# A change to a kernel

A Trainium2 kernel in Tile. Each change is traced through the code before it is run; then its result is given, and at the end why.

## The inputs

From the reference program:

~~~python
D_MODEL = 1024
BATCH = 1
SEQ = 256
DEPTH = 2
N_A_LAYERS = (DEPTH + 1) // 2
N_B_LAYERS = DEPTH - N_A_LAYERS
GDN_HEADS = 8
GDN_HEAD_DIM = 128
GDN_WIDTH = GDN_HEADS * GDN_HEAD_DIM
GDN_CONV = 4
GDN_CHUNK = 64
NSA_HEADS = 16
NSA_GROUPS = 4
NSA_HPG = NSA_HEADS // NSA_GROUPS
NSA_HEAD_DIM = 64
NSA_WIDTH = NSA_HEADS * NSA_HEAD_DIM
CMP_BLOCK = 32
CMP_STRIDE = 16
CMP_HIDDEN = 2 * NSA_HEAD_DIM
SEL_BLOCK = 64
TOP_N = 16
WINDOW = 512
Q_BLOCK = 128
N_BRANCHES = 3
N_KV_PARTS = 2 * N_BRANCHES
REL_BUCKETS = 32
REL_MAX_DIST = 128
MOE_GROUPS = 4
MOE_EXPERTS_PER_GROUP = 4
MOE_EXPERTS = MOE_GROUPS * MOE_EXPERTS_PER_GROUP
MOE_TOP_K = 2
MOE_HIDDEN = 256
DEEPNORM_ALPHA = (2 * DEPTH) ** 0.25
DEEPNORM_BETA = (8 * DEPTH) ** -0.25
LN_EPS = 1e-5
NORM_EPS = 1e-6
NEG_INF = -1e30
HEAD_DIM = 64
A_Q_HEADS = 8
A_KV_HEADS = 2
WINDOW_2 = 128
B_HEADS = 8
WIN_ROWS = 8
WIN_COLS = 16
QCOLS = 16
KCOLS = QCOLS + WIN_COLS
C_Q_HEADS = 8
C_KV_HEADS = 2
A_Q = A_Q_HEADS * HEAD_DIM
def setup_inputs(seed=0):
    out = dict(first_inputs(seed))
    for name, value in second_inputs(seed + 1).items():
        if name != "x":
            out[name + "_2"] = value
    return out
def setup_inputs(seed=0):
    import zlib
    import numpy as np
    out = dict(_drawn_inputs(seed))
    spreads = {}
    factors = {'gdn_norm_w': 8.0,
     'cmp_k_pos': 8.0,
     'cmp_v_pos': 3.503,
     'ln_mix_g': 2.679,
     'ln_ffn_g': 3.301,
     'moe_b_grp': 5.711,
     'moe_b_rt': 8.0,
     'ffn1_norm_2': 4.687,
     'mix_norm_2': 8.0,
     'sink_a_2': 8.0,
     'rpb_b_2': 4.922,
     'qnorm_c_2': 8.0,
     'knorm_c_2': 8.0,
     'ffn2_norm_2': 4.97,
     'final_norm_2': 2.734}
    for name, (base, spread) in spreads.items():
        noise = np.random.default_rng([zlib.crc32(name.encode()), seed]).standard_normal(out[name].shape)
        drawn = base * np.exp(spread * noise) if base else spread * noise
        out[name] = jnp.asarray(drawn.astype(out[name].dtype))
    for name, factor in factors.items():
        out[name] = (out[name] * factor).astype(out[name].dtype)
    return out
~~~

## The kernel

This version passes the check below. Parts that the changes do not touch are left out, as marked.

~~~python
import math
from contextlib import ExitStack
import numpy as np
import concourse.bass as bass
import concourse.tile as tile
from concourse import mybir
F32 = mybir.dt.float32
F32R = mybir.dt.float32r
I32 = mybir.dt.int32
AF = mybir.ActivationFunctionType
OP = mybir.AluOpType
AX = mybir.AxisListType
PSUM = bass.MemoryType.PSUM
D = 1024
KB = 8
# ... lines 16 to 18 left out
L = 272
# ... lines 20 to 41 left out
class K:
    def __init__(s, nc, tc, I, ctx):
        s.nc, s.tc, s.I = nc, tc, I
# ... lines 45 to 51 left out
        s.ps = pool("ps", 5, space=PSUM)
# ... lines 53 to 68 left out
        s.ones = s.cp.tile([128, 128], F32, name="ones")
# ... lines 70 to 77 left out
    def const(s, name, shape, pool=None, eng=None):
        t = (pool or s.cp).tile(shape, F32, name="c_" + name)
        (eng or s.nc.sync).dma_start(t, s.I[name])
        return t
    def table(s, name):
        s.tc.keep_in_program_order(s.nc.scalar.preload_act_table_set(name))
    def bank(s, big=False):
        return (s.pg if big else s.ps).tile([128, 512], F32, name="bankg" if big else "bank")
# ... lines 86 to 91 left out
        for _, fn in due:
# ... lines 93 to 121 left out
    def fill(s, load=True, most=None):
# ... lines 123 to 125 left out
        while len(s.groups) < min(s.ahead, most or s.ahead) and s.ngroup < s.stops[0]:
            r, back, _ = s.raws.pop(0)
# ... lines 128 to 153 left out
        (wh, wl), (xh, xl) = w, x
        mm = s.nc.tensor.matmul
        mm(out, wh, xh, start=start, stop=False, **k)
        mm(out, wh, xl, start=False, stop=False, **k)
        mm(out, wl, xh, start=False, stop=stop, **k)
    def tile1(s, kbs, x, N, tick=True, mid=False):
        ps = s.bank(True)
# ... lines 161 to 187 left out
        for _ in range(3):
# ... lines 189 to 194 left out
    def split(s, x, h, l, eng=None):
        s.nc.scalar.activation(h, x, AF.Copy)
        s.nc.vector.tensor_sub(l, x, h.bitcast(F32))
    def vec(s, name, kb):
        return s.vecs[:, VEC[name] + kb:VEC[name] + kb + 1]
    def residual_norm(s, tiles_, h, g, b, alpha=ALPHA, meta=None, pairs=False):
        nc = s.nc
        V, A, G, PE = nc.vector, nc.scalar, nc.gpsimd, nc.tensor
        r = h[:, :, :T]
        two = lambda x: x.unsqueeze(1).to_broadcast([128, 2, T])
        pb, pv = s.bank(), s.bank()
# ... lines 206 to 210 left out
        def sums(x, i, last=False):
# ... lines 212 to 215 left out
        def squares(k, w, sq=None):
            sq = s.np.tile([128, 2, T], F32, name="ln_sq", tag="ln_sq", bufs=3)[:, :w] if sq is None else sq
            A.activation(sq, r[:, k:k + w], AF.Square)
            return sq
        def centre(sq=None):
# ... lines 221 to 276 left out
        def stats():
# ... lines 278 to 289 left out
            pr = s.bank()
# ... lines 291 to 296 left out
        with s.tc.block(), s.tc.manual_schedule():
            pr = stats()
        if meta is None:
            xh = s.xp.tile([128, KB, 272], F32R, name="xh", tag="xh")
            xl = s.xp.tile([128, KB, 272], F32R, name="xl", tag="xl")
# ... lines 302 to 323 left out
    def gdn(s):
        nc, I, tc = s.nc, s.I, s.tc
        V, A, G, PE = nc.vector, nc.scalar, nc.gpsimd, nc.tensor
        f4 = lambda t: t.rearrange("p a b -> p (a b)")
        with ExitStack() as ctx:
            one = ctx.enter_context(tc.tile_pool(name="gdn", bufs=1))
            two = ctx.enter_context(tc.tile_pool(name="gdn2", bufs=2))
            s.table("natural_log_exp_and_others")
            h = s.hp.tile([128, KB, 272], F32, name="h")
            xh = s.xp.tile([128, KB, 272], F32R, name="xh", tag="xh")
            xl = s.xp.tile([128, KB, 272], F32R, name="xl", tag="xl")
# ... lines 335 to 356 left out
            X = lambda kb: (xh[:, kb, :T], xl[:, kb, :T])
# ... lines 358 to 432 left out
            def sumsq(x, dst, hd, when):
                sq = two.tile([128, T], F32, name="g_sq", bufs=3)
# ... lines 435 to 452 left out
            def key_a(hd):
                pb = s.bank()
# ... lines 455 to 458 left out
            def key_b(hd):
                kb_ = kbs[hd]
                pk = s.bank()
# ... lines 462 to 543 left out
            def query_a(hd):
                pb = s.bank()
# ... lines 546 to 552 left out
            def query_b(hd):
                pb = s.bank()
# ... lines 555 to 572 left out
            def scan_v(gr, n):
                t, c = divmod(n, 2)
                pr = slice(c * 64, c * 64 + 64)
# ... lines 576 to 587 left out
            def scan_s(gr, n):
                t, c = divmod(n - 1, 2)
                pr = slice(c * 64, c * 64 + 64)
# ... lines 591 to 601 left out
            def scan_o(gr, t):
# ... lines 603 to 613 left out
                sq = q4()
# ... lines 615 to 624 left out
            def out_a(hd):
                pb = s.bank()
# ... lines 627 to 692 left out
    def moe(s, layer, h, xh, xl):
        nc, I, tc = s.nc, s.I, s.tc
        V, A, G, PE = nc.vector, nc.scalar, nc.gpsimd, nc.tensor
# ... lines 696 to 698 left out
        with ExitStack() as ctx:
            one = ctx.enter_context(tc.tile_pool(name="moe%d" % layer, bufs=1))
            two = ctx.enter_context(tc.tile_pool(name="moe2%d" % layer, bufs=2))
            wr = one.tile([128, KB, 20], F32, name="m_wr")
            A.dma_start(wr, I["moe_r"][layer])
            br = one.tile([128, 20], F32, name="m_br")
# ... lines 705 to 710 left out
            X = lambda kb: (xh[:, kb, :T], xl[:, kb, :T])
# ... lines 712 to 733 left out
            def route():
# ... lines 735 to 743 left out
                p2, o2 = first_max(p2_, "e2")
# ... lines 745 to 882 left out
            def selector(e):
                pb = s.bank()
# ... lines 885 to 898 left out
            def down(e):
                py = [s.bank(True), s.bank(True)]
                for f in range(2):
                    wh, wl = s.nb(8)
                    for w in (wh, wl):
                        for b in range(2):
                            PE.matmul(py[b], HDs[e][:, f], w[:, b * 512:b * 512 + 512], start=f == 0 and w is wh,
                                      stop=f == 1 and w is wl)
                gc = gcol[:, e:e + 1]
                yh, yl = (two.tile([128, 2, 512], F32R, name="m_y" + x, tag="m_y" + x, bufs=4) for x in "hl")
                for b in range(2):
                    A.activation(yh[:, b], py[b], AF.Copy, scale=gc)
                    V.scalar_tensor_tensor(yl[:, b], py[b], gc, yh[:, b].bitcast(F32), op0=OP.mult, op1=OP.subtract)
                    Ys[e, b] = yh[:, b], yl[:, b]
            def combine(ps, es, m, start=True, stop=True):
                sl = slice((m % 4) * 128, (m % 4) * 128 + 128)
# ... lines 915 to 930 left out
            def overflowed():
                acc = [s.bank() for _ in range(4)]
                pgt, (pg, pu) = s.bank(), [s.bank(True) for _ in range(2)]
                xs = []
                for part in range(2):
                    xs.append(two.tile([128, KB + 2, T], F32R, name="o_x", tag="m_xg"))
                    for kb in range(KB):
# ... lines 938 to 940 left out
                        A.activation(xs[part][:, kb], pgt[:, :T], AF.Copy)
                ho = [x[:, KB:] for x in xs]
                raw = one.tile([128, 1024], F32, name="o_f", tag="m_oh")
                part = [two.tile([128, 1024], F32R, name="o_w" + x, tag="m_y" + x, bufs=4) for x in "hl"]
                so = one.tile([128, 2, T], F32, name="o_s", tag="m_sg")
                for e in range(1, 16):
                    st = {}
                    def blocks(n):
                        i = st["i"]
                        if i % 8 == 0:
                            b0 = st["base"] + i
                            A.dma_start(raw, s.W[first + b0 // 16][:, (b0 % 16) * 128:(b0 % 16) * 128 + 1024])
                            s.split(raw, *part)
                        st["i"] = i + n
                        sl = slice((i % 8) * 128, (i % 8 + n) * 128)
# ... lines 956 to 960 left out
                    s.split(so, *ho)
                    st.update(i=0, base=MOE_DN[e])
                    for f, m in [(f, m) for f in range(2) for m in range(8)]:
                        s.mm3(acc[m // 2][:, (m % 2) * T:(m % 2 + 1) * T], blocks(1), (ho[0][:, f], ho[1][:, f]),
                              e == 1 and f == 0 and m % 2 == 0, e == 15 and f == 1, skip_group_check=True)
                for m in range(8):
                    V.tensor_add(h[:, m, :T], h[:, m, :T], acc[m // 2][:, (m % 2) * T:(m % 2 + 1) * T])
# ... lines 968 to 977 left out
            s.split(gate, gs[:, :, :, 0], gs[:, :, :, 1])
# ... lines 979 to 983 left out
            s.split(sg, hh, hl)
# ... lines 985 to 1042 left out
    def nsa(s, h, xh, xl):
        nc, I = s.nc, s.I
        V, A, G, PE = nc.vector, nc.scalar, nc.gpsimd, nc.tensor
        X = lambda kb: (xh[:, kb, :T], xl[:, kb, :T])
        with ExitStack() as ctx:
            one = ctx.enter_context(s.tc.tile_pool(name="nsa", bufs=1))
            two = ctx.enter_context(s.tc.tile_pool(name="nsa2", bufs=2))
            pin = s.tc.keep_in_program_order
            TB = one.tile([128, 16, 2, 128], F32, name="n_tb", tag="n_tb")
            A.dma_start(TB, I["t5"])
            caus = s.const("caus", [128, 128], one, A)
            pin(G.tensor_add(TB[:, :, 1], TB[:, :, 1], caus.unsqueeze(1).to_broadcast([128, 16, 128])))
            cb = one.tile([128, 2, 16, 16], F32, name="n_cb")
            A.dma_start(cb, I["t5c"])
            cmask = s.const("cmask", [128, 2, 16], one, A)
            for c in range(2):
                pin(G.tensor_add(cb[:, c], cb[:, c], cmask[:, c].unsqueeze(1).to_broadcast([128, 16, 16])))
            c1 = one.tile([128, 16, 128], F32, name="n_c1", tag="n_c1")
            A.dma_start(c1, I["cmp_k1"])
            c2 = one.tile([128, 16, 128], F32, name="n_c2", tag="n_c2")
            A.dma_start(c2, I["cmp_v1"])
            w2 = s.const("cmp_w2", [128, 2, 64], one, A)
            bdm = s.const("bdm", [128, 8], one, A)
            rv = s.const("rowvalid", [128, 1], one, A)
            wg = s.const("nsa_g", [128, KB, 48], one, A)
            KP = [one.tile([128, 5, 128], F32, name="n_kp%d" % j) for j in range(2)]
            for j in range(2):
                G.memset(KP[j][:, 4], 0.0)
                A.dma_start(KP[j][:, 4, 0:16], I["cmp_pos"][j])
            for m, ps in s.linear(range(4), KB, X, T):
                j, gp = divmod(m, 2)
                for half in range(2):
                    for par in range(2):
# ... lines 1076 to 1079 left out
                        else:
                            A.activation(dst, src, AF.Copy)
            KH = one.tile([128, 2, 2, 2, T], F32R, name="n_kh")
            KL = one.tile([128, 2, 2, T], F32R, name="n_kl")
            KC = one.tile([128, 2, 2, 16], F32, name="n_kc")
            VB = one.tile([128, 2, 8, 64], F32, name="n_vb")
            hid = {}
            HV = slice(0, 64), slice(64, 128)
            def hidden(j):
# ... lines 1089 to 1093 left out
                hb = one.tile([128, 1], F32, name="n_hb%d" % j)
                V.tensor_copy(hb, pc[:, 60:61])
                hd = one.tile([128, 4, 16], F32, name="n_hid%d" % j)
                G.memset(hd, 0.0)
                A.activation(hd[:, :, 0:15], pcv[:, 0:4], AF.Silu, bias=hb)
                hid[j] = hd
            def compressed():
                s.table("exp_and_others")
                pk = s.bank()
                for half in range(2):
                    for to in range(2):
                        PE.matmul(pk[to * 64:to * 64 + 64, half * 32:half * 32 + 32], w2[:, 0], hid[0][:, half:half + 3:2],
                                  start=True, stop=True)
                V.tensor_copy(KC.rearrange("p a b c -> p (a b c)"), pk[:, :64])
                for gp in range(2):
                    hr = one.tile([128, 4, 32], F32, name="n_hr%d" % gp)
                    V.tensor_copy(hr, hid[1][:, 2 * gp:2 * gp + 2].rearrange("p a b -> p (a b)").unsqueeze(1).to_broadcast([128, 4, 32]))
                    pv = s.bank()
                    PE.matmul(pv[:, :64], hr.rearrange("p a b -> p (a b)"), w2[:, 1], start=True, stop=True)
                    V.tensor_mul(VB[:, gp], pv[:, :64].unsqueeze(1).to_broadcast([128, 8, 64]),
                                 bdm.unsqueeze(2).to_broadcast([128, 8, 64]))
# ... lines 1115 to 1129 left out
            for m, ps in s.linear(range(4), KB, X, T):
                br, gp = divmod(m, 2)
                for half in range(2):
                    pr, to = HV[half], HV[1 - half]
                    k = KH[:, half, gp, br]
                    A.activation(k[pr], ps[pr], AF.Copy)
                    V.tensor_copy(k[to], k[pr])
                    V.tensor_sub(KL[pr, gp, br], ps[pr], k[pr].bitcast(F32))
            Qs = [one.tile([128, 4, 2, T], F32R, name="n_q%d" % i, tag="n_c%d" % (i + 1)) for i in range(2)]
            Q = lambda j: Qs[j // 4][:, j % 4]
            def query(j, ps):
                for half in range(2):
                    pr, to = HV[half], HV[1 - half]
                    q = Q(j)[:, half]
                    A.activation(q[pr], ps[pr], AF.Copy, scale=0.125)
                    V.scalar_tensor_tensor(q[to], ps[pr], 0.125, q[pr].bitcast(F32), op0=OP.mult, op1=OP.subtract)
# ... lines 1146 to 1149 left out
            def cmp_softmax(gp):
                pcs = [s.bank() for _ in range(2)]
                for c in range(2):
                    for half in range(2):
                        for j in range(4):
                            o = (c * 4 + j) * 16
                            PE.matmul(pcs[half][:, o:o + 16], Q(4 * gp + j)[:, half, c * 128:(c + 1) * 128].bitcast(F32),
                                      KC[:, half, gp], start=True, stop=True)
                sl = slice(gp * 8, gp * 8 + 8)
                p = two.tile([128, 2, 8, 16], F32, name="n_pc")
                mx = two.tile([128, 2, 8], F32, name="n_cmx")
                bc = lambda a: a.unsqueeze(3).to_broadcast([128, 2, 8, 16])
# ... lines 1162 to 1168 left out
                sm = two.tile([128, 2, 8], F32, name="n_csm")
# ... lines 1170 to 1174 left out
                def turn():
# ... lines 1176 to 1178 left out
                    A.activation(PCT[:, :, gp], pt[:, :256].rearrange("p (c q) -> p c q", c=2), AF.Copy)
                s.later(2, turn)
            po = {}
            def unit(j, c):
                gp, nb = j // 4, c + 1
                nk = 128 * nb
                st = {}
                def scores():
                    P = st["P"] = two.tile([128, 2, 2, 256], F32, name="n_p", bufs=4)
                    mx = two.tile([128, 2, 2], F32, name="n_mx")
                    sm = two.tile([128, 2, 2], F32, name="n_sm")
                    pqs = [s.bank() for _ in range(2)]
                    q = Q(j)[:, :, c * 128:(c + 1) * 128]
                    for half, pq in enumerate(pqs):
                        PE.matmul(pq[:, :2 * nk].rearrange("p (a b) -> p a b", a=2), q[:, half], KH[:, half, gp, :, :nk],
                                  start=True, stop=False)
                    for half, pq in enumerate(pqs):
                        PE.matmul(pq[:, :2 * nk].rearrange("p (a b) -> p a b", a=2), q[HV[half], half],
                                  KL[HV[half], gp, :, :nk], start=False, stop=True)
                    for half, pq in enumerate(pqs):
                        tb = TB[:, 2 * j + half].rearrange("p a b -> p (a b)")[:, T - nk:]
                        for br in range(2):
                            V.tensor_tensor_reduce(P[:, half, br, :nk], pq[:, br * nk:(br + 1) * nk], tb, 1.0, -3e38,
                                                   op0=OP.add, op1=OP.max, accum_out=mx[:, half, br:br + 1])
                        V.tensor_scalar(mx[:, half], mx[:, half], -1.0, None, op0=OP.mult)
                        for br in range(2):
                            p = P[:, half, br, :nk]
                            A.activation(p, p, AF.Exp, bias=mx[:, half, br:br + 1], accum_out=sm[:, half, br:br + 1])
                    V.reciprocal(sm, sm)
                    V.tensor_mul(sm, sm, sg[:, c, 2 * j:2 * j + 2, 1:3])
                    for half in range(2):
                        for br in range(2):
                            p = P[:, half, br, :nk]
                            (G if half and br else V).tensor_scalar(p, p, sm[:, half, br:br + 1], None, op0=OP.mult)
                def turn():
                    P = st["P"]
                    for half in range(2):
                        pt = s.bank()
                        for br in range(2):
                            for b in range(nb):
                                o = (br * nb + b) * 128
                                PE.transpose(pt[:, o:o + 128], P[:, half, br, b * 128:(b + 1) * 128], s.ident)
                        PT = st[half] = two.tile([128, 512], F32, name="n_pt", bufs=4)
                        (A.copy if half else V.tensor_copy)(PT[:, :2 * nk], pt[:, :2 * nk])
                def values():
                    if c == 0:
                        po[j] = s.bank()
                    for half in range(2):
                        pr = slice(half * 64, half * 64 + 64)
                        o = po[j][pr, c * 128:(c + 1) * 128]
                        PE.matmul(o, VB[:, gp, (j % 4) * 2 + half], PCT[:, c, gp], start=True, stop=False)
                        for br in range(2):
                            for b in range(nb):
                                i = br * nb + b
                                PE.matmul(o, VT[:, b, br, 2 * gp + half], st[half][:, i * 128:(i + 1) * 128],
                                          start=False, stop=i == 2 * nb - 1)
                    if c:
                        s.split(po[j][:, :T], Oh[:, j], Ol[:, j])
                return scores, turn, values
            units = [unit(j, c) for j in range(8) for c in range(2)]
            pipe = s.pipeline(units, (0, 2, 3))
            for m, ps in s.linear(range(4), KB, X, T):
                query(m, ps)
            cmp_softmax(0)
            pvs = [s.bank(True) for _ in range(2)]
            for kb in range(KB):
                wh, wl = s.nb(4)
                for t in range(2):
                    sl = slice(t * 128, (t + 1) * 128)
                    PE.matmul(pvs[t], xh[:, kb, sl], wh, start=kb == 0, stop=False)
                    PE.matmul(pvs[t], xh[:, kb, sl], wl, start=False, stop=False)
                    PE.matmul(pvs[t], xl[:, kb, sl], wh, start=False, stop=kb == KB - 1)
                if kb % 2:
                    s.tick()
                if kb in (3, 7):
                    next(pipe)
            for t in range(2):
                A.activation(VT[:, t].rearrange("p a b c -> p (a b c)"), pvs[t], AF.Copy)
            for m, ps in s.linear(range(4, 8), KB, X, T):
                query(m, ps)
                next(pipe)
            cmp_softmax(1)
            for n, _ in enumerate(pipe):
                s.tick()
            return s.residual_norm(s.linear(range(8), KB, lambda kb: (Oh[:, kb], Ol[:, kb]), T, True), h, "lmg1", "lmb1")
    def open_second(s, ctx):
        nc, I = s.nc, s.I
# ... lines 1266 to 1272 stand in the diff
        s.sinkr = s.p2.tile([128, 2, 8], F32, name="sinkr")
        nc.sync.dma_start(s.sinkr.rearrange("p a b -> p (a b)"), I["sink_r"].to_broadcast([128, 16]))
        s.sinkm = s.const("sink_m", [128, 2, 2], s.p2)
        s.qkn = s.const("qkn", [128, 2, 4], s.p2)
    def load_rpb(s, l):
        nc = s.nc
        bt = s.p2.tile([128, 8, 2, L], F32, name="bt")
        for hd in range(8):
            if hd % 2 == 0:
                s.later(4 + 4 * hd, lambda hd=hd: nc.sync.dma_start(bt[:, hd:hd + 2], s.I["rpb"][l][:, hd:hd + 2]))
            for c in range(2):
                v = bt[:, hd, c, 16:L].rearrange("p (a b) -> p a b", b=64)
                s.later(8 + 2 * (2 * hd + c), lambda v=v: s.tc.keep_in_program_order(
                    nc.gpsimd.tensor_add(v, v, s.colm.unsqueeze(1).to_broadcast([128, 4, 64]))))
        return bt
    def rms_tile(s, st, h, kb, g, o, fast=False):
        nc = s.nc
        h = h[:, :, o:]
        n = L - o
        if kb == 0:
            if g != "fin":
                st["xh"] = s.xp.tile([128, KB, L], F32R, name="xh", tag="xh")[:, :, o:]
                st["xl"] = s.xp.tile([128, KB, L], F32R, name="xl", tag="xl")[:, :, o:]
# ... lines 1296 to 1302 stand in the diff
        if fast or last:
            nc.scalar.activation(sq, h[:, kb], AF.Square)
        else:
            nc.gpsimd.tensor_mul(sq, h[:, kb], h[:, kb])
        if kb and not last:
            nc.gpsimd.tensor_add(st["acc"], st["acc"], sq)
        if g == "fin":
            nc.scalar.activation(h[:, kb], h[:, kb], AF.Copy, scale=gv)
        else:
            xh, xl = st["xh"], st["xl"]
            nc.scalar.activation(xh[:, kb], h[:, kb], AF.Copy, scale=gv)
            nc.vector.scalar_tensor_tensor(xl[:, kb], h[:, kb], gv, xh[:, kb].bitcast(F32), op0=OP.mult,
                                           op1=OP.subtract)
        def sums():
            for b, a in enumerate(s.token_blocks(n)):
                for x in (st["acc"], sq) if last else (st["acc"],):
                    nc.tensor.matmul(ss[:, b:b + 1], x[:, a:a + 128], s.ones[:, 0:1], start=x is st["acc"],
                                     stop=x is sq or not last)
        if kb == KB - 1:
            s.later(1, sums)
# ... lines 1323 to 1325 left out
    def rms_rows(s, st, copy=True):
# ... lines 1327 to 1329 left out
        pb = s.bank()
        for b, a in enumerate(blocks):
            s.rows(pb[:, a:a + 128], rs[:, b:b + 1])
        if not copy:
            return pb[:, :n]
        rb = s.p2.tile([128, L], F32, name="rb", bufs=2)[:, :n]
        s.nc.vector.tensor_copy(rb, pb[:, :n])
        return rb
    def ffn(s, l, k, st, h, nxt, o=0):
        nc, I = s.nc, s.I
        V, A, G = nc.vector, nc.scalar, nc.gpsimd
        with ExitStack() as ctx:
            one = ctx.enter_context(s.tc.tile_pool(name="ffn%d%d" % (l, k), bufs=1))
            two = ctx.enter_context(s.tc.tile_pool(name="ffn2%d%d" % (l, k), bufs=3))
            s.table("silu_and_others")
            xh, xl = st["xh"], st["xl"]
            X = lambda kb: (xh[:, kb], xl[:, kb])
# ... lines 1347 to 1349 left out
            for j in range(22):
                pg, pu = s.tile1(KB, X, n), s.tile1(KB, X, n)
                if j == 0:
                    rb = s.rms_rows(st)
                g = two.tile([128, n], F32, name="f_g")
                u = two.tile([128, n], F32, name="f_u")
                V.tensor_mul(g, pg, rb)
                A.activation(g, g, AF.Silu)
                V.tensor_mul(u, pu, rb)
                G.tensor_mul(g, g, u)
                s.split(g, hh[:, j], hl[:, j])
            st = {}
            for m, ps in s.linear(range(8), 22, lambda kb: (hh[:, kb], hl[:, kb]), n):
                V.scalar_tensor_tensor(h[:, m, o:], ps, 0.5, h[:, m, o:], op0=OP.mult, op1=OP.add)
                s.rms_tile(st, h, m, nxt, o)
        return st
    def mixer(s, l, st, h, bt, nxt, o=0):
        nc, I = s.nc, s.I
        V, A, G, PE = nc.vector, nc.scalar, nc.gpsimd, nc.tensor
        with ExitStack() as ctx:
            one = ctx.enter_context(s.tc.tile_pool(name="mx%d" % l, bufs=1))
            two = ctx.enter_context(s.tc.tile_pool(name="mx2%d" % l, bufs=2))
            s.table("exp_and_others")
            xh, xl = st["xh"], st["xl"]
            X = lambda kb: (xh[:, kb], xl[:, kb])
            lin = lambda: s.tile1(KB, X, L)
            n = L - o
            Xo = lambda kb: (xh[:, kb, o:], xl[:, kb, o:])
            lin_o = lambda: s.tile1(KB, Xo, n)
            f2 = lambda t: t.rearrange("p a b -> p (a b)")
            NP = 6
            Pb = [one.tile([128, LP], F32, name="x_p%d" % i) for i in range(NP)]
# ... lines 1382 to 1400 stand in the diff
                V.tensor_mul(v[:, :L], ps, rb)
                def go():
                    pt = s.bank()
                    for b in range(3):
# ... lines 1405 to 1425 stand in the diff
                pk = s.bank()
                for b, o in enumerate((0, 128, 144)):
                    PE.matmul(pk[:, 2 * b:2 * b + 2], sqk[:, o:o + 128], s.half, start=True, stop=True)
                rk = s.rsqrt(pk[:, :6], 6, 1.0 / 64, 1e-6)
                def go():
                    pb = s.bank()
                    for b, o in enumerate((0, 128, 144)):
                        for hf in range(2):
# ... lines 1434 to 1440 stand in the diff
                for j, sq in enumerate(sqs):
                    for c in range(2):
                        PE.matmul(pq[:, c * 8 + 2 * j:c * 8 + 2 * j + 2], sq[:, 16 + c * 128:144 + c * 128], s.half,
                                  start=True, stop=True)
                    for hf in range(0 if o else 2):
                        i = (j % 2) * 2 + hf
                        PE.matmul(pq[32 * i:32 * i + 32, 16 + j // 2:17 + j // 2], sq[:, 0:32], s.half[:, hf:hf + 1],
                                  start=True, stop=True, tile_position=(0, 32 * i))
                w = 16 if o else 18
                rqs["r"] = s.rsqrt(pq[:, :w], w, 1.0 / 64, 1e-6, out=one.tile([128, w], F32, name="x_rq"))
            def soft(rows_, nk, mask, sink, rq):
                n = len(rows_)
                ps_ = []
                mx = two.tile([128, 2], F32, name="x_mx")[:, :n]
                sm = two.tile([128, 2], F32, name="x_sm")[:, :n]
                for i, pq in enumerate(rows_):
                    p = Pb[pn[0] % NP]
                    pn[0] += 1
                    ps_.append(p)
                    if mask is not None:
                        V.tensor_tensor_reduce(p[:, :nk], pq[:, :nk], mask(i), 1.0, -3e38, op0=OP.add, op1=OP.max,
                                               accum_out=mx[:, i:i + 1])
                    else:
                        V.reduce_max(mx[:, i:i + 1], pq[:, :nk], axis=AX.X)
                if sink is not None:
                    V.tensor_tensor(mx, mx, sink, op=OP.max)
                if rq is not None:
                    V.scalar_tensor_tensor(mx, mx, -1.0, rq, op0=OP.mult, op1=OP.mult)
                else:
                    V.tensor_scalar(mx, mx, -1.0, None, op0=OP.mult)
                for i, (p, pq) in enumerate(zip(ps_, rows_)):
                    A.activation(p[:, :nk], p[:, :nk] if mask is not None else pq[:, :nk], AF.Exp,
                                 bias=mx[:, i:i + 1], scale=rq[:, i:i + 1] if rq is not None else 1.0,
                                 accum_out=sm[:, i:i + 1])
                if sink is not None:
                    V.tensor_add(mx, mx, sink)
                    A.activation(mx, mx, AF.Exp)
                    V.tensor_add(sm, sm, mx)
                V.reciprocal(sm, sm)
                for i, p in enumerate(ps_):
                    V.tensor_scalar(p[:, :nk], p[:, :nk], sm[:, i:i + 1], None, op0=OP.mult)
                return ps_
            def turned(p, nk, evac):
                pt = s.bank()
                if nk == L:
                    for b in range(3):
                        PE.transpose(pt[:96, b * 128:(b + 1) * 128], p[:, b * 96:(b + 1) * 96], s.ident)
                    PT = two.tile([96, 3, 128], F32, name="x_pt", bufs=4)
                    evac(f2(PT), pt[:96, :384])
                else:
                    PE.transpose(pt[:16, :128], p[:, :16], s.ident)
                    PT = two.tile([16, 1, 128], F32, name="x_pt16")
# ... lines 1493 to 1511 stand in the diff
                    def turn():
                        st["t"] = turned(st["p"], nk, V.tensor_copy)
                    def values():
                        pm = s.bank()
                        nb = 3 if nk == L else 1
                        for i in range(4):
                            j, hf = 2 * u + i // 2, i % 2
                            for b in range(nb):
                                PE.matmul(pm[hf * 64:hf * 64 + 64, (i // 2) * 16:(i // 2) * 16 + 16],
                                          v(j)[:min(nk, 96), b, hf * 64:hf * 64 + 64], st["t"][:, b, 32 * i:32 * i + 16],
                                          start=b == 0, stop=b == nb - 1)
                        js = slice(2 * u, 2 * u + 2)
                        s.split(pm[:, :32].rearrange("p (j q) -> p j q", j=2), oh[:, js, 0:16], ol[:, js, 0:16])
                    return probs, turn, values
                def unit(j, c):
# ... lines 1527 to 1537 stand in the diff
                    def turn():
                        st["t"] = [turned(st["p"][hf], L, A.copy if hf else V.tensor_copy) for hf in range(2)]
                    def values():
                        if c == 0:
                            po[br, j] = s.bank()
                        o = po[br, j]
                        for hf in range(2):
                            for b in range(3):
                                PE.matmul(o[hf * 64:hf * 64 + 64, c * 128:(c + 1) * 128],
                                          v(j)[:, b, hf * 64:hf * 64 + 64], st["t"][hf][:, b], start=b == 0, stop=b == 2)
                        if c:
                            s.split(o[:, :T], oh[:, j, 16:], ol[:, j, 16:])
                    return probs, turn, values
                out = []
                pause = [lambda: None] * 3
                for u in range(2):
# ... lines 1554 to 1589 stand in the diff
                    pu = s.tile1(4, ob, n)
                    if br == 0:
                        V.scalar_tensor_tensor(mg, t, 1.0, pu, op0=OP.add, op1=OP.mult)
                    else:
                        V.scalar_tensor_tensor(t, t, 1.0, pu, op0=OP.add, op1=OP.mult)
# ... lines 1595 to 1601 stand in the diff
            st = {}
            for m, ps in s.linear(range(8), KB, lambda kb: (mh[:, kb, o:], ml[:, kb, o:]), n):
                V.scalar_tensor_tensor(h[:, m, o:], ps, 0.5, h[:, m, o:], op0=OP.mult, op1=OP.add)
                s.rms_tile(st, h, m, nxt, o)
        return st
    def second(s, h, out):
        st = {}
        for kb in range(KB):
            s.rms_tile(st, h, kb, "f1n0", 0, True)
        for l in range(2):
            o = 16 * l
            bt = s.load_rpb(l)
            st = s.ffn(l, 1, st, h, "mxn%d" % l)
            st = s.mixer(l, st, h, bt, "f2n%d" % l, o)
            st = s.ffn(l, 2, st, h, "f1n1" if l == 0 else "fin", o)
        s.flush()
        rows = s.rms_rows(st, False)
        rb = s.p2.tile([128, L], F32, name="rb", bufs=2)[:, :T]
        s.nc.scalar.activation(rb, rows, AF.Copy)
        for kb in (0, 2, 4, 6):
            eng, by = (s.nc.gpsimd, rb) if kb == 4 else (s.nc.vector, rows)
            y = h[:, kb:kb + 2, 16:]
            eng.tensor_mul(y, y, by.unsqueeze(1).to_broadcast([128, 2, T]))
# ... lines 1625 to 1631 left out
def stream(parts):
    n = sum(len(p) for p in parts)
    out = np.empty((n // 16, 128, 16, 128), np.float32)
    o = 0
    for p in parts:
# ... lines 1637 to 1645 left out
def layout(i):
# ... lines 1647 to 1664 left out
    W.append(tiles(i["gdn_w_o"][0]))
    t = np.arange(128)
    same = t[:, None] // 64 == t[None] // 64
# ... lines 1668 to 1696 left out
    W.append(tiles(i["nsa_w_o"][0][qp]))
# ... lines 1698 to 1717 left out
    gq = [g * 4 + j for j in range(4) for g in range(2)]
# ... lines 1719 to 1722 left out
    for l in range(2):
        W += ffn(l, 1)
        w = i["w_in_2"][l]
        perm = [512 + ar(128), 640 + ar(128), cols(0, gq)]
# ... lines 1727 to 1729 left out
        perm += [2304 + 512 + ar(128), 2304 + 640 + ar(128), cols(2304, gq)]
        W.append(tiles(w[:, np.concatenate(perm)]))
        rp = cols(0, gq)
        wb = i["w_branch_2"][l]
        for br in range(3):
            gt = tiles(w[:, 3072 + 1024 * br:4096 + 1024 * br]).reshape(8, 8, 128, 128)
            up = tiles(wb[br] if br == 1 else wb[br][rp]).reshape(8, 4, 128, 128)
            W.append(np.concatenate([gt, up], 1).reshape(-1, 128, 128))
# ... lines 1738 to 1744 left out
    def table(a):
        return np.stack([np.tile(np.cos(a), (2, 1)), np.tile(np.sin(a), (2, 1))], 1)
    a = angles(p, 64)
    o["ropeA"] = table(np.concatenate([a, a]))
    r_, c_ = angles(np.where(t >= 0, t // 64, -1), 32), angles(np.where(t >= 0, t % 64, p), 32)
    o["ropeC"] = table(np.concatenate([r_, r_, c_, c_]))
    rot = np.zeros((128, 2, 128), f)
    src = []
    for n, sz in ((0, 32), (1, 16)):
# ... lines 1754 to 1756 left out
        rot[k, n, m] = np.where(lo, -1.0, 1.0)
        src.append(k)
    o["rot"] = rot
    pq = np.concatenate([16 + ar(256), np.tile(ar(32), 4)])
    ok = (np.abs(pq[:, None] - p[None]) <= 128) | (p[None] < 16)
    o["maskA"] = np.where(ok, 0.0, NEG).reshape(3, 128, L).transpose(1, 0, 2)
    c = ar(64)
    st = np.clip(c - 8, 0, 48)
# ... lines 1765 to 1767 left out
    sk = i["sink_a_2"][:, gq]
# ... lines 1769 to 1771 left out
    o["qkn"] = np.stack([np.stack([qn[l], qn[l][src[1]], kn[l], kn[l][src[1]]], 1) for l in range(2)], 1)
# ... lines 1773 to 1779 left out
def program(nc, tc, I, out):
    with ExitStack() as ctx:
        k = K(nc, tc, I, ctx)
        with tc.tile_pool(name="norm", bufs=2) as k.np:
            h, xh, xl = k.gdn()
            h, xh, xl = k.moe(0, h, xh, xl)
            h, xh, xl = k.nsa(h, xh, xl)
            h = k.moe(1, h, xh, xl)
# ... lines 1788 to 1801 left out
~~~

## The check

Each version is built for the chip and then run in the instruction-level simulator with its race detector on. The run must end, and the outputs must be finite and agree with the reference within bounds. A version can fail by a data race, a semaphore race, a deadlock, NaN or inf, wrong values, a read of memory that it has not written, or a refusal by the build. The simulator fills memory that was never written with NaN and refuses most reads of bytes that still belong to an earlier tile. Tile gives a tile its slot at its first write; tiles of one tag take their slots in the order in which the code first writes them, while other ready work may be reordered; a deadlock over slots is found when the kernel is built.

## Change 1, to the kernel above

~~~diff
--- before.py
+++ after.py
@@ -1266,7 +1266,10 @@
         s.p2 = ctx.enter_context(s.tc.tile_pool(name="second", bufs=1))
         s.ropeA = s.const("ropeA", [128, 2, L], s.p2)
         s.ropeC = s.const("ropeC", [128, 2, L], s.p2)
-        s.rot = s.const("rot", [128, 2, 128], s.p2)
+        s.rot = s.p2.tile([128, 2, 128], F32R, name="rotr")
+        rot = s.p2.tile([128, 2, 128], F32, name="c_rot", tag="rms_acc")
+        nc.sync.dma_start(rot, I["rot"])
+        nc.gpsimd.tensor_copy(s.rot, rot)
         s.maskA = s.const("maskA", [128, 3, L], s.p2)
         s.colm = s.const("colm", [128, 64], s.p2)
         s.half = s.const("half", [128, 2], s.p2)
@@ -1296,7 +1299,7 @@
             st["ss"], st["n"] = s.bank(), n
         ss, gv = st["ss"], s.vec(g, kb)
         if kb == 0:
-            sq = st["acc"] = s.p2.tile([128, L], F32, name="rms_acc")[:, :n]
+            sq = st["acc"] = s.p2.tile([128, L], F32, name="rms_acc", tag="rms_acc")[:, :n]
         else:
             sq = s.p2.tile([128, L], F32, name="sq", bufs=4)[:, :n]
         last = g == "fin" and kb == KB - 1
@@ -1382,19 +1385,39 @@
             for p in Pb:
                 G.memset(p[:, L:], 0.0)
             pn = [0]
-            gain = one.tile([128, 4, L], F32, name="x_gain")
+            if not o:
+                zq = one.tile([128, 640], F32R, name="x_zq")
+                G.tensor_scalar(zq.rearrange("p (a b) -> p a b", b=128), s.ones.unsqueeze(1).to_broadcast([128, 5, 128]), 0.0, None,
+                                op0=OP.mult)
+            merged = one.tile([128, KB, L], F32, name="x_mg")
+            gq = one.tile([128, 2, L], F32, name="x_gain")
+            gain = [gq[:, 0], gq[:, 1], merged[:, 4], merged[:, 5]]
             for i in range(4):
-                V.tensor_scalar(gain[:, i], s.ropeC[:, i % 2], s.qkn[:, l, i:i + 1], None, op0=OP.mult)
-            QA = one.tile([128, 4, L], F32, name="x_qa", tag="qa")
-            KA = one.tile([128, L], F32, name="x_ka", tag="ka")
-            QKB = one.tile([128, 2, 4, L], F32, name="x_qkb", tag="qkb")
-            QC = one.tile([128, 4, L], F32, name="x_qc", tag="qa")
-            KC = one.tile([128, L], F32, name="x_kc", tag="ka")
+                V.tensor_scalar(gain[i], s.ropeC[:, i % 2], s.qkn[:, l, i:i + 1], None, op0=OP.mult)
+            HV = slice(0, 64), slice(64, 128)
+            queries = lambda n, tag: one.tile([128, 4, 2, L], F32R, name=n, tag=tag)
+            keys = lambda n, m: (one.tile([128, m, 2, L], F32R, name="x_h" + n, tag="h" + n[0]),
+                                 one.tile([128, m, L], F32R, name="x_l" + n, tag="l" + n[0]))
+            QA, KA = queries("x_qa", "qa"), keys("ka", 1)
+            QB, KB_ = queries("x_qb", "qb"), keys("b", 4)
+            QC, KC = queries("x_qc", "qa"), keys("kc", 1)
             VA = one.tile([96, 3, 128], F32, name="x_va")
             VB = one.tile([96, 3, 4, 128], F32, name="x_vb")
             VC = one.tile([96, 3, 128], F32, name="x_vc")
-            merged = one.tile([128, KB, L], F32, name="x_mg")
-            O = [two.tile([128, 2, 4, L], F32R, name="x_o", bufs=3) for _ in range(3)]
+            O = [two.tile([128, 2, 4, L], F32R, name="x_o", bufs=2) for _ in range(2)]
+            def query(x, q, o):
+                for hf in range(2):
+                    pr, to = HV[hf], HV[1 - hf]
+                    A.activation(q[pr, hf, o:], x[pr], AF.Copy)
+                    V.tensor_sub(q[to, hf, o:], x[pr], q[pr, hf, o:].bitcast(F32))
+            def key(x, k, j):
+                kh, kl = k
+                for hf in range(2):
+                    pr, to = HV[hf], HV[1 - hf]
+                    A.activation(kh[pr, j, hf], x[pr], AF.Copy)
+                    V.tensor_copy(kh[to, j, hf], kh[pr, j, hf])
+                    V.tensor_sub(kl[pr, j], x[pr], kh[pr, j, hf].bitcast(F32))
+            work = lambda: s.p2.tile([128, L], F32, name="work", tag="sq", bufs=4)
             def to_tokens(ps, dst):
                 v = two.tile([128, LP], F32, name="x_v")
                 G.memset(v[:, L:], 0.0)
@@ -1405,21 +1428,27 @@
                         PE.transpose(pt[:96, b * 128:(b + 1) * 128], v[:, b * 96:(b + 1) * 96], s.ident)
                     V.tensor_copy(dst, pt[:96, :384].rearrange("p (a b) -> p a b", a=3))
                 s.later(1, go)
-            def rope(ps, out, rot, cos, sin, sc=None, sq=None, o=0):
-                x = two.tile([128, L], F32, name="x_x")[:, o:]
+            def rope(ps, out, rot, cos, sin, parts, sc=None, sq=None, to=None, o=0):
+                x = work()[:, o:]
                 if sc is None:
                     V.tensor_mul(x, ps, rb[:, o:])
                 else:
                     V.scalar_tensor_tensor(x, ps, sc, rb[:, o:], op0=OP.mult, op1=OP.mult)
                 if sq is not None:
                     G.tensor_mul(sq[:, o:], x, x)
+                xh, xl = (t[:, o:] for t in parts)
+                s.split(x, xh, xl)
                 def go():
                     pr = s.bank()[:, :L - o]
-                    PE.matmul(pr, s.rot[:, rot], x, start=True, stop=True)
-                    y = two.tile([128, L], F32, name="x_y")[:, o:]
+                    PE.matmul(pr, s.rot[:, rot], xh, start=True, stop=False)
+                    PE.matmul(pr, s.rot[:, rot], xl, start=False, stop=True)
+                    y = work()[:, o:]
                     V.tensor_mul(y, pr, sin[:, o:])
                     G.tensor_mul(x, x, cos[:, o:])
-                    G.tensor_add(out[:, o:], x, y)
+                    r = x if to is None else to
+                    G.tensor_add(r, x, y)
+                    if out:
+                        out(r)
                 s.later(1, go)
             rqs = {}
             def key_norm(sqk, kraw):
@@ -1434,7 +1463,8 @@
                             PE.matmul(pb[hf * 64:hf * 64 + 64, o:o + 128],
                                       rk[:, 2 * b + hf:2 * b + hf + 1].to_broadcast([128, 64]), s.ident,
                                       start=True, stop=True)
-                    V.scalar_tensor_tensor(KC, kraw, 0.125, pb[:, :L], op0=OP.mult, op1=OP.mult)
+                    V.scalar_tensor_tensor(kraw, kraw, 0.125, pb[:, :L], op0=OP.mult, op1=OP.mult)
+                    key(kraw, KC, 0)
                 s.later(1, go)
             def query_norm(sqs):
                 pq = s.bank()
@@ -1493,19 +1523,20 @@
                     evac(f2(PT), pt[:16, :128])
                 return PT
             po = {}
-            def attend(br, q, k, v):
+            def attend(br, q, kk, k, v):
                 oh, ol = O[br][:, 0], O[br][:, 1]
-                def scores(pq, out, j, hf, tok, nk, **kw):
-                    pr = slice(hf * 64, hf * 64 + 64)
-                    PE.matmul(pq[out, :nk], q(j)[pr, tok], k(j)[pr, :nk], start=True, stop=True, **kw)
                 def meta(u):
                     nk = 16 if br == 1 else L
                     st = {}
                     def probs():
                         pq = s.bank()
+                        V.tensor_copy(zq.rearrange("p (a b) -> p a b", b=160)[:, :, 0:16],
+                                      q[:, 2 * u:2 * u + 2, :, 0:16].rearrange("p a b c -> p (a b) c"))
                         for i in range(4):
-                            scores(pq, slice(32 * i, 32 * i + 32), 2 * u + i // 2, i % 2, slice(0, 32), nk,
-                                   tile_position=((i % 2) * 64, 32 * i))
+                            j, hf = k(2 * u + i // 2), i % 2
+                            z = zq[:, i * 128:(i + 1) * 128]
+                            PE.matmul(pq[:, :nk], z, kk[0][:, j, hf, :nk], start=i == 0, stop=False)
+                            PE.matmul(pq[:, :nk], z[HV[hf]], kk[1][HV[hf], j, :nk], start=False, stop=i == 3)
                         st["p"], = soft([pq], nk, (lambda i: s.maskA[:, 2]) if br == 0 else None,
                                         s.sinkm[:, l, u:u + 1] if br == 0 else None,
                                         rqs["r"][:, 16 + u:17 + u] if br == 2 else (s.ones[:, 0:1] if br == 1 else None))
@@ -1527,11 +1558,11 @@
                     st = {}
                     tok = slice(16 + c * 128, 144 + c * 128)
                     def probs():
-                        pqs = []
-                        for hf in range(2):
-                            pq = s.bank()
-                            scores(pq, slice(0, 128), j, hf, tok, L)
-                            pqs.append(pq)
+                        pqs = [s.bank() for _ in range(2)]
+                        for hf, pq in enumerate(pqs):
+                            PE.matmul(pq[:, :L], q[:, j, hf, tok], kk[0][:, k(j), hf], start=True, stop=False)
+                        for hf, pq in enumerate(pqs):
+                            PE.matmul(pq[:, :L], q[HV[hf], j, hf, tok], kk[1][HV[hf], k(j)], start=False, stop=True)
                         mask = {0: lambda i: s.maskA[:, c], 1: lambda i: bt[:, 2 * j + i, c], 2: None}[br]
                         st["p"] = soft(pqs, L, mask, s.sinkr[:, l, 2 * j:2 * j + 2] if br == 0 else None,
                                        rqs["r"][:, c * 8 + 2 * j:c * 8 + 2 * j + 2] if br == 2 else None)
@@ -1554,36 +1585,43 @@
                     out += ([pause] if br < 2 else []) if o else [meta(u)]
                     out += [unit(j, c) for j in (2 * u, 2 * u + 1) for c in range(2)]
                 return out
-            units = (attend(0, lambda j: QA[:, j], lambda j: KA, lambda j: VA)
-                     + attend(1, lambda j: QKB[:, 0, j], lambda j: QKB[:, 1, j], lambda j: VB[:, :, j])
-                     + attend(2, lambda j: QC[:, j], lambda j: KC, lambda j: VC))
+            O.append(one.tile([128, 2, 4, L], F32R, name="x_o2", tag="qb"))
+            units = (attend(0, QA, KA, lambda j: 0, lambda j: VA)
+                     + attend(1, QB, KB_, lambda j: j, lambda j: VB[:, :, j])
+                     + attend(2, QC, KC, lambda j: 0, lambda j: VC))
             pipe = s.pipeline(units, (0, 2, 3))
             pk = lin()
             pv = lin()
             rb = s.rms_rows(st)
-            rope(pk, KA, 0, s.ropeA[:, 0], s.ropeA[:, 1], sc=0.125)
+            rope(pk, lambda x: key(x, KA, 0), 0, s.ropeA[:, 0], s.ropeA[:, 1], (KA[0][:, 0, 0], KA[0][:, 0, 1]), sc=0.125)
             to_tokens(pv, VA)
             for j in range(4):
-                rope(lin_o(), QA[:, j], 0, s.ropeA[:, 0], s.ropeA[:, 1], o=o)
+                q = QA[:, j]
+                rope(lin_o(), lambda x, q=q: query(x, q, o), 0, s.ropeA[:, 0], s.ropeA[:, 1], (q[:, 0], q[:, 1]), o=o)
             for j in range(4):
-                V.scalar_tensor_tensor(QKB[:, 1, j], lin(), 0.125, rb, op0=OP.mult, op1=OP.mult)
+                x = work()
+                V.scalar_tensor_tensor(x, lin(), 0.125, rb, op0=OP.mult, op1=OP.mult)
+                key(x, KB_, j)
                 s.pump = lambda: next(pipe, None)
                 to_tokens(lin(), VB[:, :, j])
-                V.tensor_mul(QKB[:, 0, j, o:], lin_o(), rb[:, o:])
+                x = work()[:, o:]
+                V.tensor_mul(x, lin_o(), rb[:, o:])
+                query(x, QB[:, j], o)
             sqk, kraw = merged[:, 7], merged[:, 6]
-            rope(lin(), kraw, 1, gain[:, 2], gain[:, 3], sq=sqk)
+            rope(lin(), None, 1, gain[2], gain[3], (KC[0][:, 0, 0], KC[0][:, 0, 1]), sq=sqk, to=kraw)
             to_tokens(lin(), VC)
             key_norm(sqk, kraw)
             sqs = [merged[:, j] for j in range(4)]
             for j in range(4):
-                rope(lin_o(), QC[:, j], 1, gain[:, 0], gain[:, 1], sq=sqs[j], o=o)
+                q = QC[:, j]
+                rope(lin_o(), lambda x, q=q: query(x, q, o), 1, gain[0], gain[1], (q[:, 0], q[:, 1]), sq=sqs[j], o=o)
             s.later(1, lambda: query_norm(sqs))
-            mh = one.tile([128, KB, L], F32R, name="x_mh", tag="qkb")
+            mh = one.tile([128, KB, L], F32R, name="x_mh", tag="hb")
             ml = None
             for br in range(3):
                 ob = lambda kb: (O[br][:, 0, kb, o:], O[br][:, 1, kb, o:])
                 for m in range(8):
-                    t = two.tile([128, L], F32, name="x_t", bufs=2)[:, o:]
+                    t = work()[:, o:]
                     mg = merged[:, m, o:]
                     V.tensor_mul(t, lin_o(), rb[:, o:])
                     A.activation(t, t, AF.Tanh, scale=0.5)
@@ -1595,7 +1633,7 @@
                         G.tensor_add(mg, mg, t)
                     if br == 2:
                         if ml is None:
-                            ml = two.tile([128, 2, 4, L], F32R, name="x_ml", tag="x_o", bufs=3).rearrange("p a b t -> p (a b) t")
+                            ml = two.tile([128, 2, 4, L], F32R, name="x_ml", tag="x_o", bufs=2).rearrange("p a b t -> p (a b) t")
                         s.split(mg, mh[:, m, o:], ml[:, m, o:])
             s.pump = None
             assert next(pipe, 0) == 0
~~~

### Trace

1. Hunks in order.
 - `open_second`: `s.rot` becomes F32R [128,2,128], filled by `nc.gpsimd.tensor_copy` from `c_rot`, which takes tag `rms_acc`.
 - `rms_tile`: the accumulator gets tag `rms_acc`.
 - Mixer setup: adds `zq` [128,640] F32R when `not o`. `gain` is half in `x_gain`, half in `merged[:, 4]` and `[:, 5]`. QA/QC are [128,4,2,L] on tag `qa`. Keys are high/low pairs on `hk`/`lk` and `hb`/`lb`, and QB is on `qb`. Two `x_o` slots remain. `query`, `key` and `work` (tag `sq`, 4 slots) are added.
 - `rope`: splits x into `parts`, runs two F32R matmuls, then calls `out`.
 - `key_norm`: writes `kraw` in place, then `key`.
 - `meta`/`unit`: scores by high/low products, with zero-padded queries in `meta`.
 - Driver: `x_o2` on `qb`, `mh` on `hb`, `t` from `work`, `ml` on `x_o` with two slots.

2. `c_rot` is 1024 bytes and the accumulator 1088, sharing one slot. The first write is the sync DMA and the last read is the GpSimd copy, both in `open_second`, before `rms_tile` in the order of use. Tile supplies the DMA wait and the release. Values are 0 and ±1, exact in F32R. Both operands are in SBUF, legal for GpSimd.

3. Does `zq` put each query where the old tiles did? It is written at columns 160i to 160i+15, and `z` starts at 128i, so the data lands at offset 32i: 0, 32, 64, 96. For i=3, `z` covers 384..511; its data is 480..495 and the preceding block ends at 335. For i=0, `z` covers 0..127 and the next block starts at 160. Everything else is `ones * 0.0` = 0, never overwritten. The 640 columns divide as 5×128 and 4×160. The source `q[:, 2*u:2*u+2, :, 0:16]` has a-stride 2L and b-stride L, so `(a b)` merges to four steps of L in the order `j = 2*u + i//2, hf = i%2`. The placement matches.

4. All eight matmuls in `meta` add into one bank across 128 rows, with start only at i=0 and stop at i=3. The start clears the written bits once; later ones accumulate, each adding zeros outside its own 16 rows. Rows 32i+16..32i+31 now hold score 0. With mask or plain maximum these give finite exponentials, and `st["t"][:, b, 32*i:32*i+16]` discards them. No NaN arises.

5. Do the K=64 products collide in that bank? The Trainium skill's PSUM page says different row tiles of one tiling mode writing one bank × quadrant collide. Order: full, rows 0–63, full, rows 64–127, full, and so on. A 128-row matmul stands between every pair of opposite half tiles and occupies both row ranges. In `unit`, half 0 and half 1 use separate banks. No two half-row tiles meet in one bank without a full matmul between them.

6. Arithmetic. `query` puts high(q) in `pr` rows and low(q) in `to` rows of slot hf. `key` puts high(k) in both. The full matmul gives qh·kh + ql·kh; the half one, `z[HV[hf]]` with `kk[1][HV[hf]]`, adds qh·kl. Only ql·kl is absent, as in `nsa`. Shapes: `q[HV[hf], j, hf, tok]` is [64,128] and `kk[1]` gives [64,272]; both operands are F32R. `tensor_sub` reads `x[pr]` and `q[pr]`, starting in one quadrant.

7. Scratch in `rope`: `split` writes `q[:, 0, o:]` and `q[:, 1, o:]`, `go` reads them in two matmuls, and afterwards `query` overwrites them. All are accesses to the same tile, so the write-after-read is tracked. `x` is multiplied by cos only after the split; its sum lands in x or `kraw`. For o=16, columns 0:16 of q stay unwritten; `tok` starts at 16, and no `meta` runs there, so `zq` is not named either.

8. Slots of `hk` and `qa`. KC's first write has moved from `key_norm`'s `go` into the `kraw` rope. Is every KA reader emitted by then? The pump is set in the j=0 pass. Tiles with it: 2 + 3×3 = 11, then the `kraw` `lin()` makes 12. Attend(0) has 10 entries (either `meta` or `pause` plus four, twice), so if one step goes per tile, indices 0..9 have been issued at pump 10. The tick body is left out. The gates need attend(0) values, index 12, before tile 19; attend(2), index 20, must not start before QC exists at tiles 14–17. Both fit one step per tile. KC at 12 and QC at 14 come after KA's and QA's last readers.

9. QB is read from index 10 (pump 11): `meta(0)` needs j=0,1, written by pump 5. `meta(1)` at index 15 needs j=2,3, written by pump 11. `x_o2` is first written by attend(2) values at index 23, after QB's last read at index 19. `mh` (8L, same size as `hb`) is first written in gate br=2, after `KB_` is done. `ml` is the third `x_o` tile and waits for O[0], whose last read is in gate br=0. No slot cycle here.

10. `work`, four slots: a rope holds x until the next tile's tick, where y is written; then the next x. That is two live plus short ones. `x = work()` before `lin()` takes its slot only at the write. Gate `t` is consumed in the same trip. The fifth tile never precedes the first one's last reader.

11. `merged` rows: 0–3 `sqs`, 4–5 gain, 6 `kraw`, 7 `sqk`. Gains 2 and 3 are last read in the `kraw` `go`, at the VC tile. Gate writes to row 0 come after the `lin_o()` whose tick issues `query_norm`. `kraw` is written in that same `go`, before `key_norm`'s `go` scales it.

12. Closures: `lambda x, q=q: query(x, q, o)` uses the mixer's `o`, rebound only inside nested functions. `attend` is called after `O.append`, so `O[2]` exists.

13. Space: removed 4352+4352+1088+8704+26112+6528 = 51136 bytes; added 2560+2176+8704+3264+13056+8704+17408 = 55872. Growth is 4736 bytes per partition in layer 0. The stream, `xp` and constant pools are left out, so the total cannot be formed.

14. Weighing: the riskiest access is the earlier KC write into KA's slot, closed by ten attend(0) steps before the twelfth tile. Space and the unseen tick remain the open risks. No printed line leads to a failure; the forecast is that the version passes.

Verdict before the run: it passes the check (chance of passing: 83 in 100).

### Result

The version failed with a data race.

~~~text
PsumBankConflict: PSUM bank conflict (core 0): PE WRITE(bank_17361) and the earlier PE WRITE(bank_17361) both use PSUM bank 2, partitions 0-31, and nothing orders them: the earlier instruction is PE instruction #6319 and engine PE is only synchronized with PE instructions through #6267. PSUM collision: two Tensor Engine matmuls from different row tiles (stationary operands at SBUF partitions 0 and 64, tiling mode 64x128) write the same PSUM bank quadrant (partitions 0-127 and 0-127) without ordering. The PE array runs different row tiles of one tiling mode concurrently; on trn2 this is NRT error 1004 (PSUM_COLLISION) at 4 or more fp32 columns per matmul and silently wrong sums at 1-2 columns.
Prior Instruction I-17364 :  PE Matmult out=[dt.float32@bank_17361_set:[[512, 128], [1, 272]]] in=[dt.float32r@x_lka_16986_set:[[272, 64], [1, 272]], dt.float32r@x_zq_16976_set:[[640, 64], [1, 128]]] start_tensor_calc=False stop_tensor_calc=False tile_size=(64, 128) tile_position=(0, 0) 
Current Instruction I-17366 :  PE Matmult out=[dt.float32@bank_17361_set:[[512, 128], [1, 272]]] in=[dt.float32r@x_lka_16986_set+17408:[[272, 64], [1, 272]], dt.float32r@x_zq_16976_set+41088:[[640, 64], [1, 128]]] start_tensor_calc=False stop_tensor_calc=False tile_size=(64, 128) tile_position=(64, 0) 
~~~

## Trying a fix

In `meta`, the earlier write I-17364 reads `x_zq` and `x_lka` at offset 0: the low product for i=0, rows 0–63. I-17366 reads `x_zq` at 41088 = 64×640+128 and `x_lka` at 17408 = 64×272: i=1, rows 64–127. Both write one `bank_17361`, all quadrants. The check does not accept the full product between them as the ordering that step 5 assumed. The slices `z[HV[hf]]` and `kk[1][HV[hf]]` set it off. This repair keeps opposite row tiles out of that bank. Separate banks would need their sums merged afterwards, so all 128 rows are used instead; this adds ql·kl with the other half's kl, the order of size of the already omitted ql·kl. `unit` and `nsa` already give each half its own bank.

~~~diff
--- before.py
+++ after.py
@@ -1537,5 +1537,5 @@
                             z = zq[:, i * 128:(i + 1) * 128]
                             PE.matmul(pq[:, :nk], z, kk[0][:, j, hf, :nk], start=i == 0, stop=False)
-                            PE.matmul(pq[:, :nk], z[HV[hf]], kk[1][HV[hf], j, :nk], start=False, stop=i == 3)
+                            PE.matmul(pq[:, :nk], z, kk[1][:, j, :nk], start=False, stop=i == 3)
                         st["p"], = soft([pq], nk, (lambda i: s.maskA[:, 2]) if br == 0 else None,
                                         s.sinkm[:, l, u:u + 1] if br == 0 else None,
~~~

All eight matmuls of `meta` now use the full row range, so no opposite row tiles meet in its bank. `key` writes both halves of the low tile, so nothing unwritten is read. No tile or byte is added. The new risk is numerical: the cross term multiplies two residuals and should stay near the size of the product already dropped. A later fault hidden by this stop remains possible, but the build has already placed every tile. Chance of passing: 88 in 100.

The patched version passed the check.

The pass confirms that this one line removes the conflict and that no later fault stopped the run; on a chip the patched version was not run. It cures the fault: every score matmul of `meta` now contracts all 128 rows, with no order added. It gives up exactly separated heads: the low product also adds this half's ql times the other half's kl, a small term that stayed within the check's bounds here. `unit` needs no mending.

## Why change 1 failed

The deciding rule is on the Trainium skill's PSUM page and in the message: different row tiles of one tiling mode may not write one bank quadrant unordered. The old `scores` also used both row halves in one bank, but `slice(32 * i, 32 * i + 32)` gave each its own quadrant.

When such tiles overlap on the array, the message gives error 1004 or silently wrong sums as the outcome. Whether the full matmul between them prevents that was not run.

The trace in hindsight. Step 5 went wrong. It asked the right question, cited the rule, and closed it with "No two half-row tiles meet in one bank without a full matmul between them." That took an intervening matmul of another tiling mode for an ordering. The skill has TensorE matmuls start and complete in program order, yet it still asks software to synchronise different row tiles that write one bank.

The printed code showed the pair directly: one `s.bank()` per `meta`, `HV[hf]` alternating, output `pq[:, :nk]` over all partitions. Comparing it with the removed `slice(32 * i, 32 * i + 32)` would have shown the lost quadrant separation. `unit`, with one bank per half, has no pair of row tiles in one bank and so proves nothing for `meta`.

Step 14 therefore ranked the KC slot reuse above the real hazard, and its "No printed line leads to a failure" is false. The offsets of step 3 and the byte sums of step 13 recount correctly.

To carry over. When matmuls of one tiling mode contract over different partition ranges and write the same quadrant of one PSUM bank, each pair of row tiles needs a synchronisation, separate banks or quadrants, or one common row range; the check does not accept a full-array matmul between them as a synchronisation.
